# A change to a kernel

A Trainium2 kernel in Tile. Each change is traced through the code before it is run; then its result is given, and at the end why.

## The inputs

From the reference program:

~~~python
D_MODEL = 1024
BATCH = 1
SEQ = 512
DEPTH = 2
N_MIXERS = 2
SB_HEADS = 16
SB_HEAD_DIM = D_MODEL // SB_HEADS
SB_BLOCK = 128
RET_HEADS = 4
RET_QK_DIM = D_MODEL // RET_HEADS
RET_V_DIM = 2 * D_MODEL // RET_HEADS
RET_CHUNK = 128
ROPE_BASE = 10000.0
MLP_HIDDEN = 4 * D_MODEL
RMS_EPS = 1e-6
GN_EPS = 1e-6
N_SB_LAYERS = (DEPTH + N_MIXERS - 1) // N_MIXERS
N_RET_LAYERS = DEPTH // N_MIXERS
F32 = jnp.float32
DEPTH_2 = 1
CHUNK = 64
EPS = 1e-6
ATT_HEADS = 8
ATT_KV_HEADS = 2
ATT_HEAD_DIM = 64
IDX_HEADS = 8
IDX_HEAD_DIM = 64
TOPK_MAX = 256
Q_BLOCK = 128
MLSTM_HEADS = 4
MLSTM_QK_DIM = 64
MLSTM_V_DIM = 128
CONV_WIDTH = 4
MIX_A = ATT_HEADS * ATT_HEAD_DIM
MIX_B = MLSTM_HEADS * MLSTM_V_DIM
D_FF = 2816
D_IN = sum(SPLIT_WIDTHS)
_drawn_inputs = setup_inputs
def setup_inputs(seed=0):
    out = dict(first_inputs(seed))
    for name, value in second_inputs(seed + 1).items():
        if name != "x":
            out[name + "_2"] = value
    return out
def setup_inputs(seed=0):
    import zlib
    import numpy as np
    out = dict(_drawn_inputs(seed))
    spreads = {}
    factors = {'ffn1_norm_2': 5.055,
     'mix_norm_2': 3.714,
     'q_norm_2': 27.159,
     'k_norm_2': 27.619,
     'idx_k_norm_2': 26.335,
     'conv_b_2': 5.229,
     'b_i_2': 200.0,
     'b_f_2': 39.256,
     'm_head_norm_2': 47.407,
     'ffn2_norm_2': 21.759}
    for name, (base, spread) in spreads.items():
        noise = np.random.default_rng([zlib.crc32(name.encode()), seed]).standard_normal(out[name].shape)
        drawn = base * np.exp(spread * noise) if base else spread * noise
        out[name] = __import__('jax').numpy.asarray(drawn.astype(out[name].dtype))
    for name, factor in factors.items():
        out[name] = (out[name] * factor).astype(out[name].dtype)
    return out
~~~

## The kernel

This version passes the check below. Parts that the changes do not touch are left out, as marked.

~~~python
import math
import numpy as np
import concourse.bass as bass
from concourse import mybir
F32 = mybir.dt.float32
F32R = mybir.dt.float32r
I32 = mybir.dt.int32
BF16 = mybir.dt.bfloat16
AF = mybir.ActivationFunctionType
ALU = mybir.AluOpType
AX = mybir.AxisListType
S = 512
D = 1024
KT = 8
EPS = 1e-6
TOPK = min(256, S // 4)
NEG = -3.0e38
DROP = -3.3e38
FAR = -1.0e30
HEAP = 70
HALVES = 4
RAWS = 3
DEPTH = 2
LAG = 4
N1 = 6
N2 = 10
ZB = 1
V1 = 4
OL = 1
FR = 0.5
PVD = 3
HL = 6
AH = 0
# ... lines 34 to 38 left out
ZT = 1
# ... lines 40 to 49 left out
WT = 2
# ... lines 51 to 60 left out
        self.hi, self.lo = hi, lo
# ... lines 62 to 64 left out
class Builder:
    def __init__(self, tc, d, out, pools):
# ... lines 67 to 78 left out
        self.wraw = set()
        self.ready = {}
        self.uid = 0
        self.stop_at = None
    def h(self, dt=F32, p=128, n=512):
        return self.hp.tile([p, n], dt, name="h", tag="h")
# ... lines 85 to 88 left out
    def ps(self, tag, p=128, n=512):
        return self.pp.tile([p, n], F32, name="ps_" + tag, tag=tag, bufs={"m": 3, "z": 4, "o": 1}[tag])
    def const(self, name, shape, dt=F32):
        return self.cp.tile(shape, dt, name=name, tag=name)
    def mm3(self, ps, lhs, rhs, first, last, skip=False):
        mm = self.nc.tensor.matmul
        mm(ps, lhs.hi, rhs.lo, start=first, stop=False, skip_group_check=skip)
        mm(ps, lhs.lo, rhs.hi, start=False, stop=False, skip_group_check=skip)
        mm(ps, lhs.hi, rhs.hi, start=False, stop=last, skip_group_check=skip)
    def mm2(self, ps, stack, rhs, first, last):
        mm = self.nc.tensor.matmul
        mm(ps, stack, rhs.lo, start=first, stop=False)
        mm(ps, stack, rhs.hi, start=False, stop=last)
    def stack(self, f, scale=None):
        nc = self.nc
        out = []
        for b in range(2):
            t = self.h(F32R)
            a = slice(64 * b, 64 * b + 64)
            o = slice(64 - 64 * b, 128 - 64 * b)
            if scale is None:
                nc.scalar.activation(t[a], f[a], AF.Copy)
                nc.vector.tensor_tensor(t[o], f[a], t[a].bitcast(F32), ALU.subtract)
            else:
                nc.scalar.activation(t[a], f[a], AF.Copy, scale=scale[a])
# ... lines 114 to 116 left out
    def doubled(self, f):
        nc = self.nc
        out = []
        for b in range(2):
            t, lo = self.h(F32R), self.h(F32R)
            a = slice(64 * b, 64 * b + 64)
            o = slice(64 - 64 * b, 128 - 64 * b)
            nc.gpsimd.memset(lo[o].bitcast(F32), 0.0)
            nc.scalar.activation(t[a], f[a], AF.Copy)
# ... lines 126 to 129 left out
    def split(self, x):
        p = self.hpair(n=x.shape[-1])
        self.nc.scalar.activation(p.hi, x, AF.Copy)
# ... lines 133 to 147 left out
    def load_ahead(self, upto):
        while self.raw_at < min(upto, len(self.seq)):
            name, i = self.seq[self.raw_at]
            src = self.d[name]
            t = self.wp.tile([128, src.shape[2]], F32, name="raw", tag="raw", bufs=RAWS)
# ... lines 153 to 168 left out
    def prep(self, ahead=AHEAD):
# ... lines 170 to 173 left out
        wait = sum(1 if v[3] is None else 2 for v in self.subs[self.pos:self.prep_at])
        if wait >= (WAHEAD if w is None and ahead > 1 else 2 * ahead):
            return False
        self.load_ahead(k + RAWS)
        if w is None:
# ... lines 179 to 184 left out
            self.ready[self.prep_at] = Pair(hi, lo)
# ... lines 186 to 188 left out
        hi = self.wp.tile([128, w], F32R, name="whi", tag="whi", bufs=HALVES)
        lo = self.wp.tile([128, w], F32R, name="wlo", tag="wlo", bufs=HALVES)
        for a, b in FIRST[:-1] if self.prep_at == 0 else [(0, w)]:
            nc.scalar.activation(hi[:, a:b], r[:, a:b], AF.Copy)
            nc.vector.tensor_tensor(lo[:, a:b], r[:, a:b], hi[:, a:b].bitcast(F32), ALU.subtract)
        self.ready[self.prep_at] = Pair(hi, lo)
        self.prep_at += 1
        return True
    def w_src(self, n):
        name, k, x, _ = self.subs[n]
        key = WOPS[x][0]
        if key[0] == "S":
# ... lines 201 to 203 left out
    def w_sum(self, n):
        if n >= len(self.subs) or self.subs[n][3] is not None:
            return
        _, k, x, _ = self.subs[n]
# ... lines 208 to 213 left out
    def w_hi(self, n):
        if n >= len(self.subs) or self.subs[n][3] is not None or n in self.whi:
# ... lines 216 to 218 left out
        t = self.wp.tile([128, 1024], F32R, name=tag, tag=tag, bufs=HALVES)
        self.nc.scalar.activation(t[:, 0:512], src, AF.Copy)
        self.whi[n] = (t[:, 0:512], t[:, 512:1024], src)
    def next(self, name):
        assert self.subs[self.pos][0] == name, (self.subs[self.pos], name)
        while self.prep_at <= self.pos:
            self.prep(1)
# ... lines 226 to 234 stand in the diff
            yield
        self.last = ps
    def w_banks(self, any512):
        out = [self.ps("z") for _ in range(4)]
        for b in out[2:]:
            self.nc.tensor.matmul(b, self.onesr, any512, start=True, stop=True)
        return out
    def w_operands(self, X, T, lift):
        ve, sc = self.nc.vector, self.nc.scalar
        lo, hi = slice(0, 256), slice(256, 512)
        for i in range(4):
            y1, y2 = lift(2 * i), lift(2 * i + 1)
            yield
            q1, q2 = self.h(), self.h()
            ve.tensor_tensor(q1[:, lo], y1[:, lo], y1[:, hi], ALU.subtract)
            ve.scalar_tensor_tensor(q2[:, lo], q1[:, lo], -1.0, y2[:, hi], ALU.mult, ALU.subtract)
            ve.scalar_tensor_tensor(q1[:, hi], q2[:, lo], -1.0, y2[:, lo], ALU.mult, ALU.subtract)
            ve.tensor_tensor(q2[:, hi], y2[:, hi], y1[:, hi], ALU.subtract)
            yield
            p1, p2 = self.hpair(), self.hpair()
            sc.activation(p1.hi, q1, AF.Copy)
            sc.activation(p2.hi, q2, AF.Copy)
            yield
            ve.tensor_tensor(p1.lo, q1, p1.hi.bitcast(F32), ALU.subtract)
            ve.tensor_tensor(p2.lo, q2, p2.hi.bitcast(F32), ALU.subtract)
            a, b = X[2 * i], X[2 * i + 1]
            T.append({"b11": a[:, lo], "b21": b[:, lo], "b22": b[:, hi], "t1": p1[:, lo], "t4": p1[:, hi],
                      "t2": p2[:, lo], "t3": p2[:, hi]})
            yield
    def w_unit(self, name, T, banks, done):
        nc = self.nc
        n = slice(0, 256)
        a, p, b, c = [t[:, n] for t in banks]
        s = self.h()
        s5, s3 = s[:, n], s[:, 256:512]
        def before(x):
            if x == 1:
                nc.scalar.activation(b, a, AF.Copy)
            elif x == 2:
                nc.scalar.activation(s5, p, AF.Copy)
            elif x == 3:
                nc.scalar.activation(c, b, AF.Copy)
            elif x == 4:
                done[0](a)
            elif x == 5:
                nc.scalar.activation(s3, c, AF.Copy)
            elif x == 6:
                done[1](b, s5)
                done[2](p, s3)
        for x, (dst, (_, y)) in enumerate(zip((a, p, b, a, c, b, c), WOPS)):
            w = self.next(name)
            before(x)
            for k in range(4):
                self.mm3(dst, w[:, k * 128:(k + 1) * 128], T[k][y], x < 2 and k == 0, k == 3, skip=True)
                if k == 1:
                    self.prep()
# ... lines 291 to 298 stand in the diff
                for k in range(2):
                    x = X[2 * s + k][:, tt * 128:(tt + 1) * 128]
                    self.mm3(pss[tt], x, w[:, k * 512:(k + 1) * 512], s == 0 and k == 0, s == 3 and k == 1)
                    yield
                if s == 3:
                    done(tt, pss[tt])
    def g_tokens_turn(self, name, X, done):
        w = [self.next(name) for _ in range(4)]
        for tts in ((0, 1), (2, 3)):
            pss = {tt: self.ps("m") for tt in tts}
            for s in range(4):
                for tt in tts:
                    for k in range(2 * s, 2 * s + 2):
                        self.mm3(pss[tt], X[k][:, tt * 128:(tt + 1) * 128], w[s][:, k % 2 * 512:k % 2 * 512 + 512], k == 0, k == 7)
                        yield
            for tt in tts:
                done(tt, pss[tt])
    def later(self, f, *a, lag=None):
        due = self.n + (LAG if lag is None else lag)
        i = len(self.pend)
        while i and self.pend[i - 1][0] > due:
            i -= 1
        self.pend.insert(i, (due, f, a))
    def atom(self):
        self.n += 1
        while self.pend and self.pend[0][0] <= self.n:
            _, f, a = self.pend.pop(0)
# ... lines 326 to 328 left out
    def flush(self):
        while self.pend:
            _, f, a = self.pend.pop(0)
            f(*a)
    def weave(self, main, chains=()):
        n = 0
        for _ in main:
            n += 1
            self.atom()
            for c in chains:
                if n % c[1] == 0:
                    next(c[0], None)
    def rsqrt_col(self, v):
# ... lines 342 to 347 left out
        for _ in range(3):
# ... lines 349 to 352 left out
    def spread(self, ps, cols, p=128):
        for tt in range(4):
            self.nc.tensor.matmul(ps[:p, tt * 128:(tt + 1) * 128], cols(tt), self.ident, start=tt == 0, stop=tt == 3)
    def rows_of(self, ps, src, rhs, n=1, at=0, step=None, first=True, last=True):
        step = step or n
        for tt in range(4):
            c = at + tt * step
            self.nc.tensor.matmul(ps[:, c:c + n], src[:, tt * 128:(tt + 1) * 128], rhs,
                                  start=first and tt == 0, stop=last and tt == 3, skip_group_check=True)
    def sumsq(self, box, m, x, scale=1.0):
# ... lines 363 to 365 left out
        if m == 0:
            box[0], box[1:] = t, []
            return
        box.append(t)
        while len(box) > (1 if m == KT - 1 else 2):
            nc.vector.tensor_tensor(box[0], box[0], box.pop(1), ALU.add)
    def mean_sq(self, box):
        ps = self.ps("o")
        self.rows_of(ps, box[0], self.ones[:, 0:1])
        return ps[:, 0:4]
    def rstd_col(self, box):
        v = self.col()
        self.nc.vector.tensor_scalar(v, self.mean_sq(box), 1.0 / D, EPS, ALU.mult, ALU.add)
        return self.rsqrt_col(v)
    def bcast(self, rcol):
        ps = self.ps("o")
        self.spread(ps, lambda tt: rcol[:, tt:tt + 1].to_broadcast([128, 128]))
        b = self.h()
        self.nc.scalar.activation(b, ps, AF.Copy)
        return b
    def norm_soon(self, st, box, n1=N1, n2=N2):
        def one():
            st["rcol"] = self.rstd_col(box)
        def two():
            st["R"] = self.bcast(st["rcol"])
        self.later(one, lag=n1)
        self.later(two, lag=n2)
    def gain_in(self, x, g):
        nc = self.nc
        p = self.hpair()
        nc.scalar.activation(p.hi, x, AF.Copy, scale=g)
        nc.vector.scalar_tensor_tensor(p.lo, x, g, p.hi.bitcast(F32), ALU.mult, ALU.subtract)
        return p
    def lifted(self, x, g):
        y = self.h()
        self.nc.scalar.activation(y, x, AF.Copy, scale=g)
        return y
# ... lines 403 to 431 left out
    def g(self, name, k, p0=0, p1=128):
        c = GAINS[name] + k
        return self.gains[p0:p1, c:c + 1]
    def mlp(self, layer, hh, X, box, nxt):
        nc = self.nc
        st = {}
        self.norm_soon(st, box)
        U = {}
# ... lines 440 to 444 left out
        def pair_done(m):
            lo, hi = slice(0, 256), slice(256, 512)
            y, z = self.h(), self.h()
            def d11(c11):
                nc.scalar.activation(y[:, lo], c11, AF.Relu)
            def d12(p, q):
                nc.vector.tensor_tensor(y[:, hi], p, q, ALU.add)
                nc.vector.scalar_tensor_tensor(y, y, 0.0, y, ALU.max, ALU.mult)
            def d22(p, q):
                nc.vector.tensor_tensor(z[:, hi], p, q, ALU.add)
            def d21(c21):
                nc.scalar.activation(z[:, lo], c21, AF.Relu, scale=-1.0)
                nc.scalar.activation(z[:, hi], z[:, hi], AF.Relu, scale=-1.0)
                nc.scalar.activation(z, z, AF.Square)
                U[m] = self.split(y)
                U[m + 1] = self.split(z)
            return d11, d12, d22, d21
        def down_done(grp, m, ps):
            if "R2" not in st:
                st["R2"] = self.h()
                nc.vector.tensor_tensor(st["R2"], st["R"], st["R"], ALU.mult)
            t = self.h()
            nc.vector.tensor_tensor(t, ps, st["R2"], ALU.mult)
            nc.vector.tensor_tensor(hh[m], hh[m], t, ALU.add)
            if grp == 3:
                nxt(m)
        T = []
        ops = self.w_operands(X, T, lambda k: self.lifted(hh[k], self.g(f"mlp{layer}", k)))
        banks = self.w_banks(X[0].hi)
        def main():
            for grp in range(4):
                for m in range(0, 8, 2):
                    if grp == 0 and m < 2 * GC:
                        for x in range(2):
                            yield from self.g_unit(f"up{layer}", X[::2] + X[1::2])
                            self.later(up_done, m + x, self.last)
                        if m == 2 * GC - 2:
                            for _ in ops:
                                pass
                    else:
                        yield from self.w_unit(f"up{layer}", T, banks, pair_done(m))
                self.flush()
                W = [U[m] for m in range(8)]
                for m in range(8):
                    yield from self.g_unit(f"dn{layer}", W)
# ... lines 490 to 492 left out
    def sb(self, nxt):
        nc = self.nc
        nc.scalar.preload_act_table_set("natural_log_exp_and_others")
        X = []
        box = [None]
# ... lines 498 to 506 left out
        hh = [None] * KT
        st = {}
# ... lines 509 to 512 left out
        def v_done(hf):
            def done(tt, ps):
                vs = [self.h(F32R) for _ in range(2)]
                def ev():
                    self.stack_values(vs, ps, st["rcol"][:, tt:tt + 1])
                self.later(ev)
                V[tt, hf] = vs
            return done
        def qk(i):
            for w in range(2):
                yield from self.g_unit("sbqk", X)
                ps = self.last
                box = {}
                def ev(ps=ps, w=w, box=box):
                    f = self.h()
                    nc.vector.scalar_tensor_tensor(f, ps, 0.125 if w == 0 else 1.0, st["R"], ALU.mult, ALU.mult)
                    Q[i, w] = self.doubled(f) if w == 0 else self.stack(f)
                self.later(ev)
        def oproj2(q):
            def ev(m, ps):
                nc.vector.tensor_tensor(hh[m], hh[m], ps, ALU.add)
                if q == 1:
                    nxt(m, hh[m])
            for m in range(8):
                if m % 4 == 0:
                    w = self.next("sbp")
                yield from self.g_unit("sbp", [O[4 + 2 * q + k] for k in range(2)], w[:, (m % 4) * 256:(m % 4) * 256 + 256])
                self.later(ev, m, self.last, lag=OL)
        def oproj(half):
            for m2 in range(4):
                w = self.next("sbo")
                for x in range(2):
                    m = 2 * m2 + x
                    yield from self.g_unit("sbo", [O[4 * half + k] for k in range(4)], w[:, x * 512:(x + 1) * 512])
                    ps = self.last
                    def ev(m=m, ps=ps):
                        nc.vector.tensor_tensor(hh[m], hh[m], ps, ALU.add)
                    self.later(ev, lag=OL)
        self.weave(self.g_tokens("sbv", X, v_done(0)))
        self.weave(qk(0))
        self.flush()
        def filler():
            for i in range(1, 8):
                yield from qk(i)
                if i == V1:
                    yield from self.g_tokens_turn("sbv", X, v_done(1))
            for m in range(KT):
                hh[m] = self.h()
                nc.sync.dma_start(out=hh[m], in_=self.d["xT"][m])
            while not all(isinstance(O.get(k), Pair) for k in range(4)):
                yield "wait"
            yield from oproj(0)
            while not all(isinstance(O.get(k), Pair) for k in (4, 5)):
                yield "wait"
            yield from oproj2(0)
# ... lines 568 to 571 left out
        def pump(n):
            for _ in range(n):
# ... lines 574 to 582 left out
        for i in range(NT + 2 + DEPTH + PVD):
            if i < NT:
                h, ch = order[i]
                while (h // 2, 1) not in Q:
# ... lines 587 to 609 left out
        self.weave(oproj2(1))
        self.flush()
        return hh
# ... lines 613 to 620 left out
    def sb_l1(self, Z, L, hc, i):
        nc = self.nc
        c = slice(FRONT[hc[1]], WIDTH[hc[1]])
# ... lines 624 to 628 left out
    def sb_l2(self, Z, L, hc, i):
        nc = self.nc
        c = slice(FRONT[hc[1]], WIDTH[hc[1]])
# ... lines 632 to 642 left out
    def sb_tri(self, Z, L, A, hc, i):
# ... lines 644 to 660 left out
        c = slice(FRONT[ch], w)
        nc.scalar.activation(e[:, c], z[:, c], AF.Exp)
        nc.scalar.activation(p.hi[:, c], e[:, c], AF.Copy)
        A[hc] = (e, p)
    def sb_alo(self, A, hc):
        e, p = A[hc]
        c = slice(FRONT[hc[1]], WIDTH[hc[1]])
        self.nc.vector.tensor_tensor(p.lo[:, c], e[:, c], p.hi[:, c].bitcast(F32), ALU.subtract)
        A[hc] = p
    def sb_pv(self, V, A, O, head):
        nc = self.nc
        ps = self.ps("m" if ZB else "o")
# ... lines 673 to 680 left out
        def ev():
            t = self.h()
            nc.scalar.activation(t[0:64], ps[64:128], AF.Copy)
# ... lines 684 to 686 left out
        self.later(ev)
    def stack_values(self, vs, ps, scale):
        nc = self.nc
        for x in range(2):
            src = ps[:, x * 256:(x + 1) * 256].rearrange("p (h c) -> p h c", c=64)
            v = vs[x].rearrange("p (h c) -> p h c", c=128)
            nc.scalar.activation(v[:, :, 0:64], src, AF.Copy, scale=scale)
            nc.vector.scalar_tensor_tensor(v[:, :, 64:128], src, scale, v[:, :, 0:64].bitcast(F32), ALU.mult, ALU.subtract)
    def mm_values(self, ps, v, a, first, last):
        mm = self.nc.tensor.matmul
        mm(ps, v, a.lo, start=first, stop=False)
        mm(ps, v, a.hi, start=False, stop=last)
    def keep(self, e, ch):
        for j, t0, c0, c1 in CHUNKS[ch]:
# ... lines 701 to 708 stand in the diff
        nc.sync.dma_start(out=cs, in_=self.d["rot"][0])
        nc.sync.dma_start(out=sn, in_=self.d["rot"][1])
        def tables():
            nc.vector.tensor_tensor(cs, cs, st["R"], ALU.mult)
# ... lines 713 to 726 stand in the diff
                    f, s, m = self.h(), self.col(1), self.col(1)
                    nc.scalar.activation(f, ps, AF.Copy, scale=st["rcol"][:, tt:tt + 1], accum_out=s)
                    nc.vector.tensor_scalar(m, s, -1.0 / 512, None, ALU.mult)
                    p = V[h, tt] = self.hpair()
                    nc.scalar.activation(p.hi, f, AF.Identity, bias=m)
# ... lines 732 to 741 stand in the diff
                nxt(m)
        def scores(h):
            q, k = Q[h, 0], Q[h, 1]
            dec = self.h()
# ... lines 746 to 752 stand in the diff
                                 c0 == 0 and x == 0, c1 == w and x == 1)
                yield
                e = self.h()
                for j, t0, c0, c1 in CHUNKS[ch]:
                    skip = j * 128 - t0
                    if skip:
                        nc.gpsimd.memset(e[:, c0:c0 + skip], 0.0)
                    nc.vector.tensor_tensor(e[:, c0 + skip:c1], z[:, c0 + skip:c1], dec[:, 0:c1 - c0 - skip], ALU.mult)
                SC[ch] = self.split(e[:, :w])
                yield
# ... lines 763 to 769 stand in the diff
                    yield
                t = self.h()
                nc.scalar.activation(t, ps, AF.Square)
                sq.append(t)
                nc.vector.tensor_tensor(G[h, et], ps, G[h, et], ALU.mult)
            for x in range(1, 4):
                nc.vector.tensor_tensor(sq[0], sq[0], sq[x], ALU.add)
# ... lines 777 to 783 left out
            yield
            rs = self.ps("o")
            self.spread(rs, lambda tt: r[:, tt:tt + 1].to_broadcast([128, 128]))
            for et in range(4):
                nc.vector.tensor_tensor(G[h, et], G[h, et], rs, ALU.mult)
                Y[h, et] = self.split(G[h, et])
            yield
# ... lines 791 to 819 stand in the diff
            self.weave(proj(h), [c])
            self.flush()
            drain(c)
# ... lines 823 to 828 stand in the diff
        self.weave(out(1))
        self.flush()
    def ffn(self, which, hh, X, st, nxt, lift, after=lambda: None):
        nc = self.nc
        U = {}
        def up_done(i, pg, pu):
            z = self.h()
            nc.vector.tensor_tensor(z, pg, st["R"], ALU.mult)
            nc.scalar.activation(z, z, AF.Silu)
            nc.vector.tensor_tensor(z, pu, z, ALU.mult)
            U[i] = self.split(z)
        def pair_done(i):
            lo, hi = slice(0, 256), slice(256, 512)
            R = st["R"]
            z, u = self.h(), self.h()
            def d11(c11):
                nc.vector.tensor_tensor(z[:, lo], c11, R[:, lo], ALU.mult)
            def d12(p, q):
                nc.vector.tensor_tensor(z[:, hi], p, q, ALU.add)
                nc.vector.tensor_tensor(z[:, hi], z[:, hi], R[:, hi], ALU.mult)
                nc.scalar.activation(z, z, AF.Silu)
            def d22(p, q):
                nc.vector.tensor_tensor(u[:, hi], p, q, ALU.add)
            def d21(c21):
                nc.vector.scalar_tensor_tensor(u[:, lo], c21, -1.0, z[:, lo], ALU.mult, ALU.mult)
                nc.vector.scalar_tensor_tensor(u[:, hi], u[:, hi], -1.0, z[:, hi], ALU.mult, ALU.mult)
                U[i] = self.split(u)
            return d11, d12, d22, d21
        def down_add(m, ps, c):
            t = self.h()
            nc.vector.scalar_tensor_tensor(t[:, c], ps[:, c], 0.5, st["R"][:, c], ALU.mult, ALU.mult)
            nc.vector.tensor_tensor(hh[m][:, c], hh[m][:, c], t[:, c], ALU.add)
        def down_done(last, m, ps):
            down_add(m, ps, slice(0, 512))
            if last:
                nxt(m)
        T = []
        ops = self.w_operands(X, T, lift)
        banks = self.w_banks(X[0].hi)
        def main():
            for gi, grp in enumerate((range(0, 8), range(8, 16), range(16, 22))):
                for i in grp:
                    if i < GC:
                        yield from self.g_unit(f"gu{which}", X[::2] + X[1::2])
                        pg = self.last
                        yield from self.g_unit(f"gu{which}", X[::2] + X[1::2])
                        self.later(up_done, i, pg, self.last)
                        if i == GC - 1:
                            for _ in ops:
                                pass
                            after()
                    else:
                        yield from self.w_unit(f"gu{which}", T, banks, pair_done(i))
                self.flush()
                W = [U[i] for i in grp]
                tail = gi == 2 and which == 2
                for m in range(7 if tail else 8):
                    yield from self.g_unit(f"fd{which}" if gi < 2 else f"fe{which}", W)
                    self.later(down_done, gi == 2, m, self.last)
                if tail:
                    w = self.next(f"fe{which}")
                    for a, b in ((0, 256), (256, 512)):
                        ps = self.ps("m")
                        for k in range(6):
                            self.mm3(ps[:, a:b], w[:, k * 128:(k + 1) * 128], [x[:, a:b] for x in W][k], k == 0, k == 5)
                            yield
                        down_add(7, ps, slice(a, b))
                        nc.sync.dma_start(out=self.out[7][:, a:b], in_=hh[7][:, a:b])
        self.weave(main(), [[ops, WT]])
        self.flush()
    def head_norm(self, x, gcol, done, p=128):
# ... lines 900 to 903 left out
        def columns():
# ... lines 905 to 911 left out
            self.later(scaled, w, lag=HL)
        def scaled(w):
# ... lines 914 to 917 left out
            done(y)
        self.later(columns, lag=3)
    def transpose_to(self, ps, x):
        self.nc.tensor.transpose(ps, x, self.ident[:x.shape[0], :x.shape[0]])
    def mixer(self, hh, X, box, nxt):
# ... lines 923 to 930 left out
        st = {}
        self.norm_soon(st, box)
# ... lines 933 to 935 left out
        def small_done(i, ps):
            R = st["R"]
            nc.vector.tensor_tensor(ikx[:64], ps[:64], R[:64], ALU.mult)
            nc.vector.tensor_tensor(gw[0:32], ps[64:96], R[64:96], ALU.mult)
            nc.vector.tensor_tensor(fgx[0:4], ps[96:100], R[96:100], ALU.mult)
            self.head_norm(ikx, self.g("idxk", 0, 0, 64), ik_done, p=64)
            self.later(lambda: late.__setitem__("iw", self.topk_weights(gw)), lag=4)
        def ik_done(ikn):
            for b0 in (0, 64):
                nc.scalar.activation(IK.hi[b0:b0 + 64], ikn[:64], AF.Copy)
                nc.vector.tensor_tensor(IK.lo[b0:b0 + 64], ikn[:64], IK.hi[0:64].bitcast(F32), ALU.subtract)
            late["ik"] = True
        def scaled(ps):
            f = self.h()
            nc.vector.tensor_tensor(f, ps, st["R"], ALU.mult)
            return f
        def units(name, n, done):
            for i in range(n):
                yield from self.g_unit(name, X)
                self.later(done, i, self.last)
        IQ = {}
        def first():
            yield from units("small", 1, small_done)
            yield from units("iq", 4, lambda i, ps: IQ.__setitem__(i, self.stack(scaled(ps))))
        self.weave(first())
# ... lines 961 to 974 left out
        def mqk():
            w = self.next("mqk")
            for h in range(4):
# ... lines 978 to 980 left out
                def ev(ps=ps, h=h):
                    a = slice(64 * (h % 2), 64 * (h % 2) + 64)
                    o = slice(64 - 64 * (h % 2), 128 - 64 * (h % 2))
                    hi, lo = self.h(F32R), self.h(F32R)
                    nc.gpsimd.memset(lo[a].bitcast(F32), 0.0)
                    nc.scalar.activation(hi[a], ps[a], AF.Copy, scale=0.0625)
                    nc.scalar.activation(hi[o], ps[a], AF.Copy, scale=0.0625)
# ... lines 988 to 990 left out
                    nc.scalar.activation(k[o], ps[o], AF.Copy, scale=0.5)
                    nc.vector.scalar_tensor_tensor(k[a], ps[o], 0.5, k[o].bitcast(F32), ALU.mult, ALU.subtract)
                    MK[h] = k
                self.later(ev)
        def mv_done(tt, ps):
            p = self.hpair()
            def ev():
                rc = st["rcol"][:, tt:tt + 1]
                nc.scalar.activation(p.hi, ps, AF.Copy, scale=rc)
                nc.vector.scalar_tensor_tensor(p.lo, ps, rc, p.hi.bitcast(F32), ALU.mult, ALU.subtract)
            self.later(ev)
# ... lines 1002 to 1004 left out
        self.weave(units("mx", 4, mx_done), [choose, gate])
        choose[1] = C1
        self.weave(self.g_tokens("mv", X, mv_done), [choose, gate])
# ... lines 1008 to 1012 left out
        GA, T = {}, {}
# ... lines 1014 to 1017 left out
        self.weave(units("mo", MO, mo_done), [choose, gate])
        self.weave(units("ga", G1, ga_done), [choose, gate])
# ... lines 1020 to 1036 left out
        def v_done(f):
                pt = self.ps("o")
                for j in range(4):
                    self.transpose_to(pt[:, j * 128:(j + 1) * 128], f[:, j * 128:(j + 1) * 128])
                for g in range(2):
                    v = self.h(F32R)
                    src = pt.rearrange("p (j x c) -> p j x c", x=2, c=64)[:, :, g]
                    vv = v.rearrange("p (j c) -> p j c", c=128)
                    nc.scalar.activation(vv[:, :, 0:64], src, AF.Copy)
                    nc.vector.tensor_tensor(vv[:, :, 64:128], src, vv[:, :, 0:64].bitcast(F32), ALU.subtract)
                    AV.append(v)
# ... lines 1048 to 1085 left out
        for _ in mls[0]:
# ... lines 1087 to 1090 left out
        for _ in att[0]:
# ... lines 1092 to 1103 left out
        def seg5():
            w = [self.next("pa"), self.next("pa")]
            pss = [self.ps("m") for _ in range(3)]
# ... lines 1107 to 1134 left out
        ps = self.ps("o")
# ... lines 1136 to 1174 left out
    def attend_all(self, AQ, KD, AV, BIAS, YA, choose, st):
# ... lines 1176 to 1179 left out
        for tb in range(4):
# ... lines 1181 to 1185 left out
            for g in range(2):
                P = []
# ... lines 1188 to 1195 left out
        for _ in prev:
# ... lines 1197 to 1203 left out
        ps = self.ps("z")
# ... lines 1205 to 1217 left out
    def attend_values(self, tb, g, P, AV, YA):
        nc = self.nc
        po = self.ps("o")
        last = None
# ... lines 1222 to 1239 left out
    def gates(self, gw, fgx, out):
# ... lines 1241 to 1243 left out
        I = self.h()
# ... lines 1245 to 1275 left out
        hi, lo = self.h(F32R), self.h(F32R)
        nc.scalar.activation(hi[0:4], M[0:4], AF.Copy)
# ... lines 1278 to 1293 left out
        ps = self.ps("o")
# ... lines 1295 to 1304 left out
    def mlstm(self, MQ, MK, MV, gates, SO, YB):
        nc = self.nc
        while "en" not in gates or 3 not in MK or 3 not in MV:
# ... lines 1308 to 1314 left out
        def spread_m(h):
# ... lines 1316 to 1320 left out
            nc.scalar.activation(MB[h], pm, AF.Copy)
# ... lines 1322 to 1335 left out
        def products(h, ch):
            c = slice(FRONT[ch], WIDTH[ch])
# ... lines 1338 to 1340 left out
            nc.scalar.activation(p.hi[:, c], e[:, c], AF.Copy)
            nc.vector.tensor_tensor(p.lo[:, c], e[:, c], p.hi[:, c].bitcast(F32), ALU.subtract)
            EW[h, ch] = p
        def values(h):
# ... lines 1345 to 1349 left out
            nc.scalar.activation(num, pn, AF.Copy)
            nc.scalar.activation(sq, pn, AF.Square)
            NUM[h] = num, sq
        def sums(h):
# ... lines 1354 to 1362 left out
            nc.scalar.activation(DEN[32 * h:32 * h + 1], ps[0:1], AF.Copy)
            nc.scalar.activation(SQ[32 * h:32 * h + 1], ps[32:33], AF.Copy)
# ... lines 1365 to 1412 left out
        while 3 not in SO:
# ... lines 1414 to 1417 left out
    def build(self):
        nc = self.nc
        P = self.panels
        P("sbv", range(2))
        P("sbqk", range(V1 + 1))
        P("sbv", range(2, 4))
        P("sbqk", range(V1 + 1, 8))
        P("sbo", [0, 1])
        P("sbp", [0, 1])
        def mlp(l):
            for g in range(4):
                for i in range(g * 4, g * 4 + 4):
                    P(f"up{l}", [i], i >= GC)
                P(f"dn{l}", range(g * 4, g * 4 + 4))
        def ffn(w):
            for g in range(2):
                for i in range(g * 8, g * 8 + 8):
                    P(f"gu{w}", [i], i >= GC)
                P(f"fd{w}", range(g * 4, g * 4 + 4))
            P(f"gu{w}", range(16, 22), True)
# ... lines 1438 to 1446 stand in the diff
        ffn(1)
        P("small", [0])
        P("iq", [0, 1])
        P("mx", [0, 1])
        P("mv", [0, 1])
        P("mo", range(MO // 2))
        P("ga", range(G1 // 2))
        P("mqk", [0])
        P("mo", range(MO // 2, 2))
        P("akv", [0])
        P("aq", [0, 1])
        P("ga", range(G1 // 2, 4))
        P("gb", range(4))
        P("pb", range(2))
# ... lines 1461 to 1466 stand in the diff
        for kt in range(KT):
            if kt in (1, 2, 4):
                w, src = self.first.pop(0)
                nc.sync.dma_start(out=w, in_=src)
            nc.sync.dma_start(out=self.xraw[kt // 4][:, kt % 4 * 512:kt % 4 * 512 + 512], in_=self.d["xT"][kt])
        ps = self.ps("o")
        for _ in range(WARM):
# ... lines 1474 to 1483 left out
        box, box2 = [None], [None]
        def ready(gain, X, hh=None):
            def f(m, h):
                self.sumsq(box, m, h)
                X.append(self.gain_in(h, self.g(gain, m)))
            return f if hh is None else lambda m: f(m, hh[m])
        stop = self.stop_at
        X = []
        hh = self.sb(ready("mlp0", X))
        if stop == "sb":
            return hh
        X, Y = [], X
        self.mlp(0, hh, Y, box, ready("mix1", X, hh))
# ... lines 1497 to 1503 stand in the diff
        def both(m):
            self.sumsq(box, m, hh[m])
            self.sumsq(box2, m, hh[m], scale=self.g("fin", m))
            X.append(self.gain_in(hh[m], self.gg[:, m:m + 1]))
        self.mlp(1, hh, Y, box, both)
        st = {}
        def two_norms():
            r1 = st["r1"] = self.rstd_col(box)
# ... lines 1512 to 1517 left out
        def spread_r():
            st["R"] = self.bcast(st["rr"])
        def residual():
            R1 = self.bcast(st["r1"])
            def one(kt):
                nc.vector.scalar_tensor_tensor(hh[kt], hh[kt], self.g("fin", kt), R1, ALU.mult, ALU.mult)
            for kt in range(KT):
                self.later(one, kt, lag=6 * kt + 6)
        self.later(two_norms, lag=N1)
        self.later(spread_r, lag=N2)
        X, Y = [], X
        self.ffn(1, hh, Y, st, ready("mixn", X, hh), lambda k: self.lifted(hh[k], self.gg[:, k:k + 1]), residual)
        if stop == "ffn1":
            return hh
        X, Y = [], X
        self.mixer(hh, Y, box, ready("f2", X, hh))
        if stop in ("mix", "dbg"):
            return hh
        st = {}
        self.norm_soon(st, box)
        self.ffn(2, hh, X, st, lambda m: nc.sync.dma_start(out=self.out[m], in_=hh[m]),
                 lambda k: self.lifted(hh[k], self.g("f2", k)))
# ... lines 1540 to 1542 left out
for _name, _w in (("mix0", 8), ("mix1", 8), ("mlp0", 8), ("mlp1", 8), ("fin", 8), ("f1", 8), ("mixn", 8), ("f2", 8),
# ... lines 1544 to 1547 left out
def _units(w, kt=8):
    K, N = w.shape
    return w.reshape(K // (128 * kt), kt, 128, N // 128, 128).transpose(0, 3, 2, 1, 4).reshape(-1, N // 128, 128, kt * 128)
def _pair(u):
    n, p, c = u.shape
    return u.reshape(n // 2, 2, p, c).transpose(0, 2, 1, 3).reshape(n // 2, p, 2 * c)
def _tok(w):
    N = w.shape[1]
    return w.reshape(2, 4, 128, N // 512, 512).transpose(3, 0, 2, 1, 4).reshape(-1, 128, 2048)
def layout(x, w_sb_in, w_sb_out, w_ret_in, w_ret_out, g_mix, g_mlp, w_mlp_up, w_mlp_down, g_final,
# ... lines 1558 to 1562 left out
    d["xT"] = x[0].T.reshape(8, 128, S)
    def full(w, kt=8):
        u = _units(w, kt)
        return _pair(u.reshape(-1, 128, kt * 128))
    def woven(a, b):
        ua, ub = _units(a)[0], _units(b)[0]
        return _pair(np.stack([ua, ub], axis=1).reshape(-1, 128, 1024))
    def quarter(w):
        return _pair(_pair(_units(w, 4).reshape(-1, 128, 512)))
    def apart(w):
        return w.reshape(8, 128, -1)[[0, 2, 4, 6, 1, 3, 5, 7]].reshape(1024, -1)
    w = w_sb_in[0]
    d["sbqk"] = woven(w[:, :1024], w[:, 1024:2048])
    d["sbv"] = _tok(w[:, 2048:])
    d["sbo"] = quarter(w_sb_out[0][:512])
    d["sbp"] = np.concatenate([_pair(_pair(_pair(_units(w_sb_out[0][r:r + 256], 2)[0]))) for r in (512, 768)])
    for l in range(2):
        d[f"up{l}"] = full(apart(w_mlp_up[l]))
# ... lines 1581 to 1589 stand in the diff
        d[f"gu{i}"] = woven(apart(wg), apart(wu))
        d[f"fd{i}"] = full(wd[:2048])
        d[f"fe{i}"] = full(wd[2048:], 6)
    w = w_in_2[0]
    small = np.zeros((1024, 128), f)
    small[:, 0:64] = w[:, 1280:1344]
    small[:, 64:68] = w[:, 2376:2380]
    small[:, 68:76] = w[:, 1344:1352]
    small[:, 96:100] = w[:, 2380:2384]
    d["small"] = _units(small)[0]
    d["iq"] = full(w[:, 768:1280])
    d["akv"] = full(w[:, 512:768])
    d["aq"] = full(w[:, 0:512])
    d["mx"] = full(w[:, 1352:1864])
    d["mv"] = _tok(w[:, 1864:2376])
    d["mo"] = full(w[:, 2384:2896])
    d["ga"] = full(w[:, 2896:3920])
    d["gb"] = full(w[:, 3920:4944])
    mqk = [np.concatenate([m[h] for m in ((w_mq_2[0], w_mk_2[0]) if h % 2 == 0 else (w_mk_2[0], w_mq_2[0]))], axis=1) for h in range(4)]
    d["mqk"] = np.concatenate(mqk, axis=1).reshape(1, 128, 512)
    d["pa"], d["pb"] = quarter(w_proj_a_2[0]), quarter(w_proj_b_2[0])
    d["wo"] = full(w_out_2[0])
# ... lines 1612 to 1615 left out
    for name, vec in (("mix0", g_mix[0]), ("mix1", g_mix[1]), ("mlp0", g_mlp[0]), ("mlp1", g_mlp[1]), ("fin", g_final),
                      ("f1", ffn1_norm_2[0]), ("mixn", mix_norm_2[0]), ("f2", ffn2_norm_2[0]),
                      ("convb", conv_b_2[0]), ("mhead", m_head_norm_2[0])):
        put(name, vec.reshape(-1, 128).T)
    for name, vec in (("qn", q_norm_2[0]), ("kn", k_norm_2[0]), ("idxk", idx_k_norm_2[0])):
        put(name, np.concatenate([vec, vec]).reshape(128, 1))
    put("convw", conv_w_2[0].reshape(4, 4, 128).transpose(2, 1, 0).reshape(128, 16))
    put("bi", b_i_2[0].reshape(4, 1))
    put("bf", b_f_2[0].reshape(4, 1))
# ... lines 1625 to 1628 left out
    ang = (inv[:, None] * np.arange(S, dtype=f)[None, :]).astype(f).astype(np.float64)
    d["rot"] = np.stack([np.cos(ang), np.sin(ang)]).astype(f)
    rel = np.arange(S)[None, :] - np.arange(128)[:, None]
# ... lines 1632 to 1634 left out
def trace(tc, d, out, stop=None, manual=False):
    import contextlib
    with contextlib.ExitStack() as st:
        pool = lambda name, **kw: st.enter_context(tc.tile_pool(name=name, **kw))
        pools = (pool("const", bufs=1), pool("weights", bufs=2), pool("heap", bufs=HEAP), pool("small", bufs=24),
# ... lines 1640 to 1644 left out
        hh = b.build()
        if hh:
            for m in range(KT):
                tc.nc.sync.dma_start(out=out[m], in_=hh[m])
def kernel(**inputs):
    import concourse.bacc as bacc
    import concourse.tile as tile
    from concourse.bass_utils import run_bass_kernel_spmd
    arrays = layout(**{k: np.asarray(v) for k, v in inputs.items()})
    nc = bacc.Bacc("TRN2", target_bir_lowering=False, num_devices=1)
    d = {k: nc.dram_tensor(k, a.shape, mybir.dt.from_np(a.dtype), kind="ExternalInput").ap() for k, a in arrays.items()}
    out = nc.dram_tensor("outT", (8, 128, S), F32, kind="ExternalOutput").ap()
# ... lines 1657 to 1660 left out
    return np.ascontiguousarray(np.asarray(got).reshape(D, S).T)[None]
~~~

## The check

Each version is built for the chip and then run in the instruction-level simulator with its race detector on. The run must end, and the outputs must be finite and agree with the reference within bounds. A version can fail by a data race, a semaphore race, a deadlock, NaN or inf, wrong values, a read of memory that it has not written, or a refusal by the build. The simulator fills memory that was never written with NaN and refuses most reads of bytes that still belong to an earlier tile. Tile gives a tile its slot at its first write; tiles of one tag take their slots in the order in which the code first writes them, while other ready work may be reordered; a deadlock over slots is found when the kernel is built. The race detector takes semaphore waits and drains, with what follows from them, as order. Queue order serves between TensorE's matmuls and transposes, except in the row-tile case below; on another engine it does not order a compute instruction's write after an earlier compute instruction's read, whatever the distance. It also counts as data races, when nothing orders them, two engines on one PSUM bank and 32-partition quadrant, reads included; two matmuls from different row tiles of one tiling mode into one bank and quadrant; and two Pool instructions in which different Q7 cores both read or both write the same 16 partitions, the cores being counted from each operand's start partition. A wait on an engine's compute instruction covers its earlier compute instructions. Most reads of SBUF or PSUM bytes last written under another tensor's name are refused, padding included.

## Change 1, to the kernel above

~~~diff
--- before.py
+++ after.py
@@ -226,9 +226,9 @@
         p = self.ready.pop(self.pos)
         self.pos += 1
         return p
-    def g_unit(self, name, X, w=None):
+    def g_unit(self, name, X, w=None, ps=None):
         w = w or self.next(name)
-        ps = self.ps("m")
+        ps = self.ps("m") if ps is None else ps
         n = len(X)
         for k in range(n):
             self.mm3(ps, w[:, k * 128:(k + 1) * 128], X[k], k == 0, k == n - 1)
@@ -291,8 +291,8 @@
                 if k % 2:
                     yield
         self.later(done[3], c, lag=1)
-    def g_tokens(self, name, X, done):
-        pss = [self.ps("z" if i == ZT else "m") for i in range(4)]
+    def g_tokens(self, name, X, done, pss=None):
+        pss = pss or [self.ps("z" if i == ZT else "m") for i in range(4)]
         for s in range(4):
             w = self.next(name)
             for tt in range(4):
@@ -701,8 +701,12 @@
             d = c0 + j * 128 - t0
             self.nc.gpsimd.affine_select(out=e[:, d:d + 128], in_=e[:, d:d + 128], pattern=[[1, 128]], compare_op=ALU.is_ge,
                                          fill=0.0, base=0, channel_multiplier=-1)
-    def ret(self, hh, X, box, nxt):
-        nc = self.nc
+    def ret(self, hh, X, box, nxt, lift):
+        nc = self.nc
+        T = []
+        ops = self.w_operands(X, T, lift)
+        banks = self.w_banks(X[0].hi)
+        XA = X[::2] + X[1::2]
         st = {}
         self.norm_soon(st, box)
         cs, sn = self.h(), self.h()
@@ -713,14 +717,41 @@
             nc.vector.tensor_tensor(sn, sn, st["R"], ALU.mult)
         self.later(tables, lag=N2)
         Q, V, G, SC, Y = {}, {}, {}, {}, {}
-        def rotate(h, which, p1, p2):
+        def rotate(h, which, p1, p2, sign=1.0):
             f = 1.0 if which == 0 else 1.0 / 16
             ts = [self.h() for _ in range(4)]
-            for t, p, c in zip(ts, (p1, p2, p1, p2), (cs, sn, sn, cs)):
-                nc.vector.scalar_tensor_tensor(t, p, f, c, ALU.mult, ALU.mult)
+            for t, p, c, g in zip(ts, (p1, p2, p1, p2), (cs, sn, sn, cs), (f, f * sign, f, f * sign)):
+                nc.vector.scalar_tensor_tensor(t, p, g, c, ALU.mult, ALU.mult)
             nc.vector.tensor_tensor(ts[0], ts[0], ts[1], ALU.subtract)
             nc.vector.tensor_tensor(ts[2], ts[2], ts[3], ALU.add)
             Q[h, which] = [self.split(ts[0]), self.split(ts[2])]
+        def qk_pair(h, which):
+            lo, hi = slice(0, 256), slice(256, 512)
+            p1, p2 = self.h(), self.h()
+            def d21(c21):
+                nc.scalar.activation(p2[:, lo], c21, AF.Copy)
+                rotate(h, which, p1, p2, -1.0)
+            return (lambda c11: nc.scalar.activation(p1[:, lo], c11, AF.Copy),
+                    lambda p, q: nc.vector.tensor_tensor(p1[:, hi], p, q, ALU.add),
+                    lambda p, q: nc.vector.tensor_tensor(p2[:, hi], p, q, ALU.add), d21)
+        def g_pair(h, c):
+            lo, hi = slice(0, 256), slice(256, 512)
+            R = st["R"]
+            y, z = G[h, c], G[h, c + 1] = self.h(), self.h()
+            def second(t, p, q, g):
+                nc.vector.tensor_tensor(t[:, hi], p, q, ALU.add)
+                nc.vector.scalar_tensor_tensor(t[:, hi], t[:, hi], g, R[:, hi], ALU.mult, ALU.mult)
+            def d11(c11):
+                nc.vector.tensor_tensor(y[:, lo], c11, R[:, lo], ALU.mult)
+            def d12(p, q):
+                second(y, p, q, 1.0)
+                nc.scalar.activation(y, y, AF.Silu)
+            def d21(c21):
+                nc.vector.scalar_tensor_tensor(z[:, lo], c21, -1.0, R[:, lo], ALU.mult, ALU.mult)
+                nc.scalar.activation(z, z, AF.Silu)
+                DONE.add((h, c))
+            return d11, d12, lambda p, q: second(z, p, q, -1.0), d21
+        DONE = set()
         def v_done(h):
             def done(tt, ps):
                 def ev():
@@ -732,10 +763,6 @@
                     nc.vector.scalar_tensor_tensor(p.lo, f, m, p.hi.bitcast(F32), ALU.add, ALU.subtract)
                 self.later(ev)
             return done
-        def g_done(h, c, ps):
-            f = G[h, c] = self.h()
-            nc.vector.tensor_tensor(f, ps, st["R"], ALU.mult)
-            nc.scalar.activation(f, f, AF.Silu)
         def out_done(last, m, ps):
             nc.vector.tensor_tensor(hh[m], hh[m], ps, ALU.add)
             if last:
@@ -746,7 +773,7 @@
             nc.sync.dma_start(out=dec, in_=self.d["decay"][h])
             for ch in "ABC":
                 w = WIDTH[ch]
-                z = self.ps("z")
+                z = self.ps("m")
                 for j, t0, c0, c1 in CHUNKS[ch]:
                     for x in range(2):
                         self.mm3(z[:, c0:c1], k[x][:, j * 128:(j + 1) * 128], q[x][:, t0:t0 + c1 - c0],
@@ -763,7 +790,7 @@
         def values(h):
             sq = []
             for et in range(4):
-                ps = self.ps("z")
+                ps = self.ps("m")
                 for ch in "ABC":
                     for j, t0, c0, c1 in CHUNKS[ch]:
                         self.mm3(ps[:, t0:512], V[h, j][:, et * 128:(et + 1) * 128], SC[ch][:, c0:c1], ch == "A", j == 2)
@@ -791,29 +818,36 @@
         def out(pair):
             W = [Y[2 * pair + x, et] for x in range(2) for et in range(4)]
             for m in range(8):
-                yield from self.g_unit("reto", W)
+                yield from self.g_unit("reto", W, ps=banks[m % 4])
                 self.later(out_done, pair == 1, m, self.last)
         def proj(h):
             for which in range(2):
-                yield from self.g_unit("retqk", X)
-                p1 = self.last
-                yield from self.g_unit("retqk", X)
-                self.later(rotate, h, which, p1, self.last)
-            yield from self.g_tokens("retv", X, v_done(h))
+                if h == 0:
+                    yield from self.g_unit("retqk", XA)
+                    p1 = self.last
+                    yield from self.g_unit("retqk", XA)
+                    self.later(rotate, h, which, p1, self.last)
+                else:
+                    yield from self.w_unit("retqk", T, banks, qk_pair(h, which))
+            yield from self.g_tokens("retv", X, v_done(h), banks)
         def gate(h):
-            for c in range(4):
-                yield from self.g_unit("retg", X)
-                self.later(g_done, h, c, self.last)
+            for c in (0, 2):
+                yield from self.w_unit("retg", T, banks, g_pair(h, c))
         def chain(h):
             yield from scores(h)
-            while (h, 3) not in G:
+            while (h, 2) not in DONE:
                 yield
             yield from values(h)
         def drain(c):
             for _ in c[0]:
                 pass
-        self.weave(proj(0))
+        self.weave(proj(0), [[ops, WT]])
+        for _ in ops:
+            pass
         self.flush()
+        for m in range(8):
+            nc.sync.dma_start(out=self.spill[m], in_=hh[m])
+        hh[:] = [None] * 8
         c = [chain(0), 4]
         self.weave(gate(0), [c])
         for h in range(1, 4):
@@ -823,6 +857,9 @@
             c = [chain(h), 4]
             self.weave(gate(h), [c])
             if h == 2:
+                for m in range(8):
+                    hh[m] = self.h()
+                    nc.sync.dma_start(out=hh[m], in_=self.spill[m])
                 self.weave(out(0), [c])
         self.flush()
         drain(c)
@@ -1438,9 +1475,9 @@
             P(f"fe{w}", range(4))
         mlp(0)
         for h in range(4):
-            P("retqk", [2 * h, 2 * h + 1])
+            P("retqk", [2 * h, 2 * h + 1], h > 0)
             P("retv", [2 * h, 2 * h + 1])
-            P("retg", [2 * h, 2 * h + 1])
+            P("retg", [2 * h, 2 * h + 1], True)
             if h >= 2:
                 P("reto", range((h - 2) * 4, (h - 2) * 4 + 4))
         mlp(1)
@@ -1461,6 +1498,7 @@
         P("pa", range(2))
         P("wo", range(4))
         ffn(2)
+        self.spill = nc.dram_tensor("spill", (8, 128, S), F32, kind="Internal").ap()
         self.setup()
         self.xraw = [self.wp.tile([128, 2048], F32, name="raw", tag="raw", bufs=RAWS) for _ in range(2)]
         self.load_ahead(1)
@@ -1497,7 +1535,7 @@
         if stop == "mlp0":
             return hh
         X, Y = [], X
-        self.ret(hh, Y, box, ready("mlp1", X, hh))
+        self.ret(hh, Y, box, ready("mlp1", X, hh), lambda k: self.lifted(hh[k], self.g("mix1", k)))
         if stop == "ret":
             return hh
         X, Y = [], X
@@ -1581,9 +1619,9 @@
         d[f"dn{l}"] = full(w_mlp_down[l])
     w = w_ret_in[0]
     qk = np.concatenate([w[:, :1024].reshape(1024, 4, 256), w[:, 1024:2048].reshape(1024, 4, 256)], axis=2)
-    d["retqk"] = full(qk.reshape(1024, 2048))
+    d["retqk"] = full(apart(qk.reshape(1024, 2048)))
     d["retv"] = _tok(w[:, 2048:4096])
-    d["retg"] = full(w[:, 4096:])
+    d["retg"] = full(apart(w[:, 4096:]))
     d["reto"] = full(w_ret_out[0])
     for i, (wg, wu, wd) in ((1, (ffn1_w_gate_2[0], ffn1_w_up_2[0], ffn1_w_down_2[0])),
                             (2, (ffn2_w_gate_2[0], ffn2_w_up_2[0], ffn2_w_down_2[0]))):
~~~

### Trace

1. Hunks in order.
 - `g_unit` gains `ps=None`, so the caller may supply the PSUM tile.
 - `g_tokens` gains `pss=None`, likewise.
 - `ret` head: `T`, `ops`, `banks = self.w_banks(...)` (four "z" tiles) and `XA`.
 - `rotate` gains `sign`; `qk_pair`, `g_pair` and `DONE` are new (heap "h" tiles).
 - `g_done` is removed.
 - `scores` and `values` move from tag "z" to tag "m".
 - `out` uses `banks[m % 4]`; `proj` and `gate` use `w_unit`; `retv` uses `banks`.
 - `hh` is spilled to DRAM after `proj(0)` and reloaded at `h == 2`.
 - Panels: `retqk` for h > 0 and `retg` get the third flag. `spill` is declared, the `lift` argument is passed, and `apart` is applied in the layout.

2. PSUM slots. Tag z has 4 buffers and `banks` holds all four through `ret`. The visible z users, `scores` and `values`, now take "m" (3 buffers). `proj(0)` holds `p1` and `self.last`, and no chain runs beside it. Later `g_tokens`, `w_unit` and `out` take no "m" tile. Lines 777 to 783 are left out; no visible line of `ret` takes another z. The tag counts fit.

3. Written bits. `w_unit` puts start only on x < 2 (banks a and p), and x = 2 accumulates in b onto an ACT copy. This needs the bits of b and c to be set. `w_banks` sets them with a 512-column matmul. `g_tokens` and `out` restart those banks with start=True, but they write all 512 columns and 128 partitions, so the bits are set again. The Trainium skill's PSUM page says that any matmul write sets the bits of its columns. Does a late reader lose its bank? `self.later(done[3], c, lag=1)` runs at the next atom. `g_tokens` has touched only `pss[0]` by then, and `out` only `banks[0]`. `out_done` has lag 4, and the same bank returns four units later. All close.

4. Signs and order. In `ffn` the second output is negated in both halves. `qk_pair` leaves `p2` negated and passes -1.0 to `rotate`, which applies it to both `p2` products. `g_pair` negates z in `second(z, p, q, -1.0)` and in `d21`, before Silu. `XA` matches the `apart` row order, while `retv` keeps natural order with `X[2 * s + k]`. `st["R"]` exists before `gate(0)`, at the latest by `self.flush()`. `DONE` gets (h, 2) at the first atom after the gate, or in the flush. The values are right.

5. Spill. `hh[:] = [None] * 8` acts in place on the list that `ready` and `lift` read. `ops` is drained before it, so `lifted` is finished. `out_done` runs only after the reload. Whether Tile orders the two DMAs over the plain DRAM tensor is not settled by the printed lines. This stays open unless something earlier decides.

6. Heap size. `HEAP = 70` slots of tag "h". `hpair` is left out. `split` uses `.hi` and `.lo`, each as wide as its source. 70 slots of [128, 512] F32 are 140 KiB, so a 1024-wide tile under tag "h" would need 280 KiB, more than the 224 KiB per partition that the Trainium skill's SBUF page gives. A pair therefore counts as two slots.
 Held until `proj(3)`/`gate(3)`:
 - X: 8 pairs = 16.
 - T's `p1`, `p2`: four trips of two pairs = 16. `T` keeps slices of them.
 - `cs`, `sn`, `R`: 3.
 The total is 35, with hh gone after the spill.

7. First trip, h = 1, chain(0). `w_unit` yields on odd k: 14 atoms per unit. `gate(0)` is 28 atoms, so the chain gets 7 steps. `scores` yields twice per ch, so 6 steps finish it and the seventh waits on `DONE`. `proj(1)` then gives chain steps at n = 4, 8, and so on. `values` yields three times per et, so by n = 28 two squares exist. The second unit's `d21` runs at n = 29. Live then: 35 + V0 8 + SC0 6 + G0 4 + sq 2 + Q[1,0] 4 + p1, p2 2 + `s3` of the next `retg` panel 1 = 62. The four `ts` of `rotate` make 66. This fits. V1 is written from about n = 57, while V0 is last read at n = 48, so the two do not add.

8. Middle trip, h = 2, chain(1). The counts are the same, but Y[0, 0..3], four pairs or 8 slots, is also live, because `out(0)` comes later. At n = 29: 35 + Y0 8 + V1 8 + SC1 6 + G1 4 + sq 2 + Q[2,0] 4 + p1, p2 2 + `s3` 1 = 70. `rotate` then writes `ts[0]` (no slot).
 Can an earlier instruction release one?
 - `p1` and `p2` are read again by the remaining `ts` writes.
 - `ts[0]` waits for `ts[1]` in the subtract.
 - V1 and SC1 are needed until et = 3, and G1 is multiplied in place.
 - sq is summed only after et = 3. The next square, `t = self.h()` for et 2, is written after `ts` in code order and so gets its slot behind it.
 - "m" has three buffers. Even if the matmuls of et 2 run, V1 still has et 3 readers and no tile of the chain is freed.
 - Y0, X and T have later readers by construction.
 No release can come without the blocked tile. This is a cycle.

9. Is the count sensitive to the interleaving? The reload at `h == 2` is a second test, at a point with no `rotate` temporaries. After `gate(2)`, `scores(2)` is finished and Q[2] is dead. Live: 35 + Y0 and Y1 16 + V2 8 + SC2 6 + G2 4 = 69. The loop then does `hh[m] = self.h()` with a DMA, eight times: 77 against 70. hh[0] fits, hh[1] does not.
 `out(0)` can fill the banks, but `out_done` for m = 1 needs hh[1]. m = 5 needs `banks[1]` back, so Y0 and Y1 stay held through m = 7. `values(2)` needs `t` tiles ordered after hh, so its "m" tiles are not freed and et = 3 cannot write. V2 and SC2 therefore stay held. This is the same cycle, with seven slots missing.

10. Consistency with the passing constant. Before the change the same point held X 16 + hh 8 + 3 = 27, plus Y 16, V 8, SC 6, G 4 = 61, and sq with temporaries stayed under 70. The change adds T's 16 slots, and spilling hh returns only 8 of them, until the reload takes those 8 back. The totals agree with HEAP = 70 being enough before and short now.

11. Ranking. The spill's DRAM order is open, but a build that cannot give slots never reaches it. The shortage in step 8 comes first and the one in step 9 is larger. Both follow from code order, and the cycle is found when the kernel is built. The forecast is a deadlock over heap slots; the residual doubt is the unseen `hpair`.

Verdict before the run: it deadlocks (chance of passing: 13 in 100).

### Result

The version deadlocked.

~~~text
DeadlockException: Deadlock detected!
Tile h_8898 (needed by I-8899, InstDMACopy from kernel.py::862) is waiting for a slot of tag 'h' (without tag= or offset=, a tile's tag is its name) of pool 'heap' (bufs=70); all of that tag's slots are held by h_6144, h_6145, h_6182, h_6183, h_6223, h_6224, h_6262, h_6263, h_6303, h_6304, h_6342, h_6343, h_6383, h_6384, h_6410, h_6411, h_6420, h_6421, h_6481, h_6482, h_6483, h_6484, h_6507, h_6537, h_6538, h_6539, h_6540, h_6610, h_6611, h_6612, h_6613, h_6657, h_6658, h_6659, h_6660, h_7726, h_7727, h_7731, h_7732, h_7736, h_7737, h_7741, h_7742, h_8521, h_8522, h_8536, h_8537, h_8572, h_857 [cut]
Tile raw_9334 (needed by I-9335, InstDMACopy from kernel.py::156) is waiting for a slot of tag 'raw' (without tag= or offset=, a tile's tag is its name) of pool 'weights' (bufs=3); all of that tag's slots are held by raw_9006, raw_9091, raw_9160.
Tile ps_m_9124 (needed by I-9125, InstMatmult from kernel.py::95) is waiting for a slot of tag 'm' of pool 'psum' (bufs=3); all of that tag's slots are held by ps_m_8932, ps_m_8989, ps_m_9059.
Tile wlo_9209 (needed by I-9210, InstActivation from kernel.py::220) is waiting for a slot of tag 'wlo' (without tag= or offset=, a tile's tag is its name) of pool 'weights' (bufs=4); all of that tag's slots are held by wlo_9053, wlo_9100, wlo_9142, wlo_9164.
If the tiles on a line above must be live at the same time, raise bufs= for their tag or give some of them another tag.
  line 1695, in kernel: with tile.TileContext(nc) as tc:
~~~

## Trying a fix

Step 9 names this fault: `h_8898` is written by the reload at line 862, while `ps_m_9124`, likely et 3 of `values(2)`, waits behind three held m tiles. The printed `h` list is cut. One repair is to let `values(2)` write its squares before the reload takes slots.

~~~diff
--- before.py
+++ after.py
@@ -858,4 +858,6 @@
             self.weave(gate(h), [c])
             if h == 2:
+                self.flush()
+                drain(c)
                 for m in range(8):
                     hh[m] = self.h()
~~~

The flush enters (2, 2) in `DONE`, so the drain ends. From 69 slots the first square takes the 70th and frees an m tile; et 3 runs, and V2 and SC2 return 14. Afterwards 35 + 24 for Y0 to Y2 + 8 for hh is 67. `proj(3)` peaks near 68. The margin of one slot at the first square is thin, and the order of the two DMAs over `spill`, hidden so far, is the larger doubt. Chance of passing: 72 in 100.

The patched version passed the check.

The run confirms that tracing the rest of `chain(2)`, its squares included, before the reload ends the deadlock, and that no second fault stops the check; it was not run on a chip. It does not prove the forecast's totals of 67 and 68. The code bears out `ps_m_9124` as et 3: from the reload until `scores(3)` only `values(2)` takes "m" tiles, one per et, and the three held ids and this one all come after `h_8898`. The patch cures the fault and gives up the weaving of `chain(2)` with `out(0)`, whose `[c]` is now spent.

## Why change 1 failed

The check section gives the rule: a tile takes its slot at its first write, and tiles of one tag are first written in code order. A square traced after the reload therefore cannot pass a blocked `hh` tile, though it alone would free an "m" bank for et 3. Before the change `hh` stayed in its slots: there was no reload ahead of the squares, and by step 10's count nine slots were free at that point.

On a chip. The build stops while the instructions are being ordered, so no program exists and nothing reaches a chip.

The trace in hindsight. Step 9 has the real cycle, but step 8 was ranked first by error.

Step 8, "No release can come without the blocked tile": by n = 28 the squares of et 0 and 1 are issued, so with the in-place products their "m" banks return. et 2 and et 3 both run without an "h" slot and free V1's 8 and SC1's 6. The message has the build past that `rotate`.

Step 9, "with seven slots missing": seven are short for all of `hh` at once, but by the code three more would break the cycle. With `hh[0]` to `hh[3]` loaded, all four banks return, m = 4 to 7 run and Y's 16 slots come free.

Step 11, "The shortage in step 8 comes first": the reload's is the one reported.

Step 6 assumed the left-out `hpair`; the adjacent held ids bear it out. Step 5's spill order is closed for the checker by the patched version, which keeps the spill.

To carry over. When a change adds tiles held across a phase and reloads others midway, count the tag's live slots at the reload. Then find which queued work can still run without a new slot, including through its PSUM buffers, before calling it a cycle.
